# A change to a kernel

A Trainium2 kernel in raw Bass for eight cores. Each change is traced through the code before it is run; then its result is given, and at the end why.

## The inputs

From the reference program:

~~~python
D_MODEL = 1024
BATCH = 1
SEQ = 1024
DEPTH = 1
HG_HEADS = 4
HG_DK = 128
HG_DV = 128
HG_W = HG_HEADS * HG_DK
HG_VW = HG_HEADS * HG_DV
HG_CHUNK = 64
SB_HEADS = 8
SB_DH = 64
SB_W = SB_HEADS * SB_DH
DA_HEADS = 4
DA_DH = 64
DA_DV = 2 * DA_DH
DA_QK = DA_HEADS * 2 * DA_DH
DA_W = DA_HEADS * DA_DV
REL_BUCKETS = 32
REL_MAX_DIST = 128
D_FF = 2816
CONV_W = 3
Q_BLOCK = 128
N_BRANCH = 3
RMS_EPS = 1e-6
IN_SPLITS = (HG_W, HG_W, HG_VW, HG_VW,
             SB_W, SB_W, SB_W,
             DA_QK, DA_QK, DA_W,
             N_BRANCH * D_MODEL)
IN_WIDTH = sum(IN_SPLITS)
kernel_name = 'hybrid_hgrn2_stickbreak_diffattn_block'
_drawn_inputs = setup_inputs
def setup_inputs(seed: int = 0) -> dict:
    key = jax.random.key(seed)
    ks = jax.random.split(key, 18)
    def nrm(k, shape, scale):
        return jax.random.normal(k, shape, jnp.float32) * scale
    ff2 = 2 * D_FF
    return {
        'x': nrm(ks[0], (BATCH, SEQ, D_MODEL), 1.0),
        'attn_norm_w': 1.0 + nrm(ks[1], (DEPTH, D_MODEL), 0.05),
        'w_in': nrm(ks[2], (DEPTH, D_MODEL, IN_WIDTH), D_MODEL ** -0.5),
        'hgrn_lower_bounds': nrm(ks[3], (DEPTH, HG_W), 0.5),
        'hgrn_onorm_w': 1.0 + nrm(ks[4], (DEPTH, HG_DV), 0.05),
        'w_hgrn_out': nrm(ks[5], (DEPTH, HG_VW, D_MODEL), HG_VW ** -0.5),
        'w_sb_out': nrm(ks[6], (DEPTH, SB_W, D_MODEL), SB_W ** -0.5),
        'diff_lambda': nrm(ks[7], (DEPTH, 4, DA_DH), 0.1),
        'diff_onorm_w': 1.0 + nrm(ks[8], (DEPTH, DA_DV), 0.05),
        'w_diff_out': nrm(ks[9], (DEPTH, DA_W, D_MODEL), DA_W ** -0.5),
        'rel_bias': nrm(ks[10], (REL_BUCKETS, DA_HEADS), 0.5),
        'w_out': nrm(ks[11], (DEPTH, D_MODEL, D_MODEL), D_MODEL ** -0.5),
        'ffn_norm_w': 1.0 + nrm(ks[12], (DEPTH, D_MODEL), 0.05),
        'w_up': nrm(ks[13], (DEPTH, D_MODEL, ff2), D_MODEL ** -0.5),
        'conv_w': nrm(ks[14], (DEPTH, CONV_W, ff2), CONV_W ** -0.5),
        'conv_b': nrm(ks[15], (DEPTH, ff2), 0.01),
        'w_down': nrm(ks[16], (DEPTH, D_FF, D_MODEL), D_FF ** -0.5),
        'final_norm_w': 1.0 + nrm(ks[17], (D_MODEL,), 0.05),
    }
def setup_inputs(seed=0):
    import zlib
    import numpy as np
    out = dict(_drawn_inputs(seed))
    spreads = {}
    factors = {'hgrn_onorm_w': 3.697, 'conv_b': 8.0, 'diff_onorm_w': 3.813, 'ffn_norm_w': 3.15}
    for name, (base, spread) in spreads.items():
        noise = np.random.default_rng([zlib.crc32(name.encode()), seed]).standard_normal(out[name].shape)
        drawn = base * np.exp(spread * noise) if base else spread * noise
        out[name] = __import__('jax').numpy.asarray(drawn.astype(out[name].dtype))
    for name, factor in factors.items():
        out[name] = (out[name] * factor).astype(out[name].dtype)
    return out
~~~

## The kernel

This version passes the check below. Parts that the changes do not touch are left out, as marked.

~~~python
from contextlib import ExitStack
import math
import numpy as np
import concourse.bass as bass
from concourse import mybir
F32 = mybir.dt.float32
F32R = mybir.dt.float32r
I32 = mybir.dt.int32
ALU = mybir.AluOpType
ACT = mybir.ActivationFunctionType
AX = mybir.AxisListType
CORES = 8
P = 128
S = 1024
D = 1024
KT = D // P
HALF = 512
NT = S // P
HALO = 2
HALO_ROWS = 32
NQ = P + HALO
OWN = slice(HALO, NQ)
HEADS = 4
DH = 64
BT = 512 // P
LEVELS = 7
STEPS = LEVELS + 1
FT = 2816 // P
DOWN_LAG = 3
EPS = 1e-6
NEG = -1e30
CAUSAL = 3 * NEG
EXP_CAP = 40.0
QK_SCALE = DH ** -0.5
HG_SCALE = P ** -0.5
LAM_INIT = 0.8 - 0.6 * math.exp(0.0)
BUCKETS, MAX_DIST = 32, 128
# ... lines 38 to 45 left out
OWN_FIRST, OWN_BETWEEN = 4, 3
X_SLOT = (0, 1, 2, 3, 4, 2, 3, 0)
NORMS = (2, 3, 0, 4, 1, 5, 6, 7)
PAST = S - P
ASC = S + 1
DESC = 2 * P - 1
ROW = ASC + DESC
HG, SB, DA = range(3)
LEFT, RIGHT, BOTH = range(3)
W_IN = {"hq": 0, "hf": 4, "hv": 8, "hg": 12, "sq": 16, "sk": 20, "sv": 24, "dq": 28, "dk": 32, "dv": 36, "gate": 40}
SLOTS, LATE_SLOTS = 4, 3
RAW_SLOTS, W_RAW, K_RAW, V_RAW, A_RAW = 9, 8, 8, 1, 4
BANKS = 4
# ... lines 59 to 76 left out
    for kind, args in mlp_sequence():
# ... lines 78 to 80 left out
AT = {u: n for n, u in enumerate(UNITS)}
def own_after(q):
    units = [(kind, u) for kind in "QG" for u in range(4)]
    at = q - OWN_FIRST
# ... lines 85 to 97 left out
    add = lambda kind, args, unit, parts=KT: groups.append((kind, args, AT[unit], parts))
    values = lambda b, w: [add("V", (b, half, i), ("in", W_IN[w] + 2 * (half == RIGHT))) for half, i in value_order(b)]
    col = lambda w, u: ("in", W_IN[w] + u)
    for q in range(CHUNKS):
        for half in [half for half, i in value_order(HG) if i == q]:
            add("V", (HG, half, q), ("in", W_IN["hv"] + 2 * (half == RIGHT)), KT if q >= RAW_CHUNKS else 2 * KT)
        for kind, u in own_after(q):
# ... lines 105 to 133 left out
GROUPS = make_groups()
GROUP_AT = {(kind, args): g for g, (kind, args, _, _) in enumerate(GROUPS)}
def last_unit(g, part):
    kind, args, unit, parts = GROUPS[g]
    if kind == "V":
        b, half, i = args
# ... lines 140 to 142 left out
    if kind in ("F", "K"):
# ... lines 144 to 147 left out
def used_events():
    at = {AT["down", f]: ("down_ps", f + 1) for f in range(FT)}
# ... lines 150 to 153 left out
USED = used_events()
# ... lines 155 to 161 left out
LATE = SPLIT_OF[AT["down", 0]]
def before(i):
    size, first = (SLOTS, 0) if i < LATE else (LATE_SLOTS, LATE)
# ... lines 165 to 167 left out
def lo_by(i):
    return "dve" if i < SLOTS else "pool"
# ... lines 170 to 177 stand in the diff
    waiting, consumed = [], set()
    def parts_of(*names, together=1):
        out = []
        for first in range(0, len(names), together):
            block = names[first:first + together]
            counts = [1 if name[0] == "down" else GROUPS[GROUP_AT[name]][3] for name in block]
            for part, name in [(part, name) for part in range(counts[0]) for name in block]:
# ... lines 185 to 188 left out
                unit, count = (AT["down", name[1][0]], 1) if down else (GROUPS[g][2], last_unit(g, part))
# ... lines 190 to 192 left out
                at = state["split"]
# ... lines 194 to 205 left out
    def run(parts, between=()):
        between = list(between)
        for n, steps in enumerate(parts):
            while between and between[0][0] <= n:
                order.append(between.pop(0)[1])
            order.extend(steps)
        order.extend(step for _, step in between)
    def wide(steps):
        return [(at if at <= 16 else 16 + (at - 16) // 2 if at <= 112 else at - 48, step) for at, step in steps]
    values = lambda b: parts_of(*[("V", (b, half, i)) for half, i in value_order(b)])
# ... lines 216 to 223 left out
        at = lambda n, *steps: [(n, step) for step in steps]
# ... lines 225 to 265 left out
    run(values(SB), wide(
        [(3, ("hg_state", 2)), (20, ("hg_halo", 2)), (20, ("hg_turn", 3))] + levels[:1]
        + levels[1:2] + [(30, ("hg_state", 3))] + levels[2:4] + [(41, ("hg_halo", 3))] + levels[4:]))
    order.append(("sb_setup",))
# ... lines 270 to 277 stand in the diff
    da = [(4, ("da_bias",)), (5, ("da_halo", 0)), (4, ("da_halo_exp",)), (9, ("da_logits", 0, 0)), (3, ("da_halo_norm",)),
          (6, ("da_logits", 0, 1)), (4, ("da_exp", 0)), (6, ("da_halo", 1)), (10, ("da_comb", 0)), (18, ("da_turn", 0))]
# ... lines 280 to 299 left out
    run(mlp, [(len(mlp) - at, ("up_tail", 2 * FT + n)) for n, at in enumerate((3,))])
    order.append(("norm3",))
    assert not waiting
    return order
# ... lines 304 to 316 stand in the diff
    for at, step in enumerate(ORDER):
        step_at[step] = at
    group_end = {}
    for g, (_, _, unit, parts) in enumerate(GROUPS):
# ... lines 321 to 326 left out
    slot = 0
    free = []
    for count, at in ((RAW_SLOTS, lambda i: 0),
                      (W_RAW, lambda i: group_end[SPLITS[LATE - SLOTS + i // 2]]),
                      (K_RAW, lambda i: step_at["da_logits", HEADS - 1, 1]),
                      (V_RAW, lambda i: step_at["da_pv", HEADS - 1]),
                      (A_RAW, lambda i: step_at["evac", GROUP_AT["y", (DA, KT - 1)]])):
# ... lines 334 to 338 left out
        at, slot = min(free)
# ... lines 340 to 345 left out
PLACES, ISSUED_AT = make_places()
def product(eng, out, a_hi, a_lo, b_hi, b_lo, start, stop):
    eng.matmul(out, a_hi, b_hi, start=start, stop=False, skip_group_check=True)
    eng.matmul(out, a_hi, b_lo, start=False, stop=False, skip_group_check=True)
    return eng.matmul(out, a_lo, b_hi, start=False, stop=stop, skip_group_check=True)
def f32(ap):
    return ap.bitcast(F32)
def at_least(eng, sem, value):
    if value > 0:
        eng.wait_ge(sem, value)
# ... lines 356 to 359 left out
const_in rows_in sb_const_in done evacuated hi_act hi_pool lo_dve lo_pool
sq_ok sq_half sq_sum_ok xw_ok ss_ok ln_ok rstd_ok col_ps col_ln col_ok y_ok hT_hi hT_lo ones_ok own_ok own_in head_in0 head_in1 halo_in levels_in x_own_in final_in
v_hi values_out q_hi zeroed
sg_ok abs_ok exp_ok lnf_ok logf_ok tiny_ok scan_ok arg_ok hg_x krow_ps turned krow_ok
# ... lines 364 to 370 stand in the diff
c0_ok c1_ok silu_ok a_ok a_hi a_lo down_ps sq3_ok mean3_ok ln3_ok r3_ok yw3_ok y3_dve y3_act stored
"""
def program(nc, dram, out):
    with ExitStack() as outer:
# ... lines 375 to 377 left out
        bias_rows = nc.dram_tensor("bias_rows", [HEADS, ROW], F32).ap()
        def sb(ctx, name, shape, dt=F32):
            return ctx.enter_context(nc.sbuf_tensor(name, shape, dt))
# ... lines 381 to 387 left out
        ident = sb(stay, "ident", [P, P])
# ... lines 389 to 402 left out
        def filler(ctx, name, columns):
            sb(ctx, name, [P, columns])
        region_a, region_b = ExitStack(), ExitStack()
# ... lines 406 to 409 left out
        with ExitStack() as start:
# ... lines 411 to 414 left out
            hot = sb(start, "hot", [BUCKETS, ROW + HEADS])
            lam4 = sb(start, "lam4", [P, 4, DH])
        with ExitStack() as hg:
# ... lines 418 to 423 left out
            sg, later = oT[HG], oT[SB][:].rearrange("p h q -> p (h q)")
# ... lines 425 to 428 left out
            krow = sb(hg, "hg_krow", [1, P])
            levels = sb(hg, "hg_levels", [P, STEPS, P], I32)
# ... lines 431 to 447 stand in the diff
        da_q = sb(region_a, "da_q", [P, HEADS, 2, NQ], F32R)
        hq = sb(region_a, "da_hq", [P, HEADS, HALO_ROWS])
        bias = sb(region_a, "da_bias", [P, 2, S])
        bias_h = sb(region_a, "da_bias_h", [P, S])
# ... lines 452 to 461 left out
        flip = lg[:, 0, HALF:HALF + P]
        filler(region_a, "a_rest", 2 * KT * S - (2 * HEADS * NQ + HEADS * HALO_ROWS + 6 * S + NT * NQ
                                                 + NT * 8 + 3 * KT * NQ + 2 * HEADS * NQ + HEADS * P + 2 * NQ))
        filler(region_b, "v_kept", 2 * NT * 4 * P)
# ... lines 466 to 472 stand in the diff
        x2 = sb(region_b, "x2", [P, KT, NQ])
        sq2 = sb(region_b, "sq2", [P, KT, NQ])
        h2 = sb(region_b, "h2", [P, KT, NQ])
        c = sb(region_b, "c", [P, C_SLOTS, 2, P])
# ... lines 477 to 487 left out
        ps = [outer.enter_context(nc.psum_tensor(f"ps{i}", [P, 2 * HALF], F32)) for i in range(4)]
        bank = lambda b: ps[b // 2][:, (b % 2) * HALF:(b % 2 + 1) * HALF]
        T0, T1 = ps[2], ps[3]
        keys = lambda u: (k01, k23)[u // 2][:, u % 2]
        block = outer.enter_context(nc.Block())
        s = sem
        g_of = lambda kind, *args: GROUP_AT[kind, args]
# ... lines 495 to 498 left out
        xslot = lambda l: (hge[:, 0:HALF], hge[:, HALF:S], logf[:, 0:HALF])[l % 3]
        kq = logf[:, HALF:S]
# ... lines 501 to 506 stand in the diff
                if slot < count:
                    return tiles[:, slot]
                slot -= count
        def x_of(q):
            return xr[X_SLOT[q]][:]
        def x_loaded(eng, q):
            eng.wait_ge(x_in[X_SLOT[q]], 16 if q < X_SLOTS else 32)
        def raw_loaded(eng, n):
            eng.wait_ge(raw_in[n % IN_FLIGHT], 16 * (n // IN_FLIGHT + 1))
# ... lines 516 to 518 left out
        def out_wait(eng, g):
            count = sum(is_plain(n) == is_plain(g) for n in range(g + 1))
            eng.wait_ge(s["values_out" if is_plain(g) else "evacuated"], count)
        def used_wait(eng, n):
            signal, count = USED[n]
# ... lines 524 to 538 left out
        def _(sp):
# ... lines 540 to 585 left out
            for at, step in enumerate(ORDER):
# ... lines 587 to 589 left out
                elif kind == "rows":
                    sp.wait_ge(s["row_ok"], 3)
                    sp.dma_start(bias_rows, rowmask[:]).then_inc(s["rows_out"], 16)
                elif kind == "hg_gate":
                    sp.wait_ge(s["rows_out"], 16)
                    sp.wait_ge(s["hT_lo"], CHUNKS)
                    sp.dma_start(levels[:], dram["hg_levels"]).then_inc(s["levels_in"], 16)
# ... lines 597 to 609 stand in the diff
                        src = bias_rows[0, r % 2:r % 2 + PAST]
                        src = bass.AP(src.tensor, src.offset, [[ROW, HEADS], [1, PAST]])
                        sp.dma_start(bias_h[r:r + (HEADS - 1) * HALO_ROWS + 1:HALO_ROWS, P:S], src).then_inc(s["halo_in"], 16)
# ... lines 613 to 616 left out
                elif kind == "x_own":
                    sp.wait_ge(s["da_pv"], HEADS)
# ... lines 619 to 630 left out
        def _(pool):
            pool.memset(ones[:], 1.0).then_inc(s["ones_ok"], 1)
            def copy(out_ap, in_ap):
                return pool.tensor_scalar(out_ap, in_ap, 1.0, 0.0, ALU.mult, ALU.add)
# ... lines 635 to 647 left out
            for step in ORDER:
# ... lines 649 to 653 left out
                elif kind == "hg_gate":
# ... lines 655 to 659 left out
                    out_wait(pool, g_of("V", HG, RIGHT, 0))
                    copy(v_own[:], v_plain[:, 0, 0]).then_inc(s["zeroed"], 1)
                elif kind == "hg_diag":
                    pool.wait_ge(s["arg_ok"], HEADS)
# ... lines 664 to 686 stand in the diff
                    pool.memset(hq[:], 0.0)
                    pool.memset(bias_h[:, P:S], 0.0).then_inc(s["zeroed"], 1)
                    pool.memset(bias_h[:, 0:P], CAUSAL)
                elif kind == "da_bias":
                    pool.wait_ge(s["halo_in"], 16 * 5)
                    pool.tensor_tensor(bias_h[:, P:S], bias_h[:, P:S], pad[:, P:S], ALU.add).then_inc(s["pad_ok"], 1)
# ... lines 693 to 704 left out
        def _(act):
            act.preload_act_table_set(EXP_LN)
            def split_hi(n):
                if hi_by(n) == "act":
                    make_hi(act, n)
                    act.activation(ring(n, 0), raw_of(SPLITS[n]), ACT.Copy).then_inc(s["hi_act"], 1)
            def evacuate(g):
                kind, args = GROUPS[g][:2]
                ps_g = bank(g % BANKS)
                if kind == "V":
                    b, half, i = args
                    act.wait_ge(s["done"], g + 1)
# ... lines 717 to 723 stand in the diff
                        act.wait_ge(s["zeroed"], 2)
                    if b == HG and i < RAW_CHUNKS:
                        act.wait_ge(s["col_ok"], i + 1)
                        act.activation(v_plain[:, i, 0, cols], ps_g, ACT.Identity, scale=column[:, i:i + 1]).then_inc(s["values_out"], 1)
                    elif b != SB:
                        act.activation(v_plain[:, i, 0, cols], ps_g, ACT.Copy).then_inc(s["values_out"], 1)
                    else:
                        act.activation(v[:, i, 0, cols], ps_g, ACT.Copy).then_inc(s["v_hi"], 1)
# ... lines 732 to 745 stand in the diff
                    cols = slice(HALF * h, HALF * (h + 1))
                    act.wait_ge(s["done"], g + 1)
                    at_least(act, s["turned"], u)
                    act.activation(hge[:, cols], ps_g, ACT.Abs).then_inc(s["abs_ok"], 1)
                    act.wait_ge(s["abs_ok"], n + 1)
                    act.activation(hge[:, cols], hge[:, cols], ACT.Exp, scale=-1.0).then_inc(s["exp_ok"], 1)
                    act.wait_ge(s["exp_ok"], n + 1)
                    act.activation(hge[:, cols], hge[:, cols], ACT.Ln, bias=1.0).then_inc(s["lnf_ok"], 1)
                    if h == 1:
                        out_wait(act, g)
                        act.activation(f128[:, u:u + 1], logf[:, P:P + 1], ACT.Exp).then_inc(s["tiny_ok"], 1)
                        act.activation(k128[:, u:u + 1], hge[:, P:P + 1], ACT.Exp, scale=-1.0).then_inc(s["tiny_ok"], 1)
# ... lines 758 to 773 stand in the diff
                    act.wait_ge(s["zeroed"], 4)
                    act.activation(da_q[:, u, 0], ps_g[:, 0:NQ], ACT.Copy, scale=QK_SCALE)
                    for h in range(2):
                        rows = slice(DH * h, DH * (h + 1))
                        act.activation(hq[rows, u, HALO * h:HALO * (h + 1)], ps_g[rows, 0:HALO], ACT.Copy,
                                       scale=QK_SCALE).then_inc(s["q_hi"], 1)
                elif kind == "out":
                    d = args[0]
                    out_wait(act, g)
# ... lines 783 to 785 left out
            def up(n):
                if n < 2 * FT:
# ... lines 788 to 792 left out
                    act.activation(c[:, f % C_SLOTS, i], bank(g % BANKS)[:, OWN], ACT.Identity, bias=taps[:, 3:4],
                                   scale=taps[:, 2:3]).then_inc(s["c0_ok"], 1)
# ... lines 795 to 802 left out
            def finish(b, part):
# ... lines 804 to 820 left out
                for i in range(2):
                    act.activation(r[:, 2 * i:2 * i + 2], bank(4 + i)[:, 0:2 * NQ].rearrange("p (h q) -> p h q", h=2), ACT.Ln,
                                   bias=eps, scale=1.0 / P).then_inc(s["fin_ln"], 1)
# ... lines 824 to 846 stand in the diff
                        act.activation(oT[SB][rows, u], bank(7)[rows, cols], ACT.Copy).then_inc(s["so_hi"], 1)
            for step in ORDER:
                kind, args = step[0], step[1:]
                if kind == "hi":
# ... lines 851 to 977 left out
        def _(dve):
# ... lines 979 to 983 left out
            def evacuate(g):
                kind, args = GROUPS[g][:2]
                ps_g = bank(g % BANKS)
                if is_plain(g):
                    return
                if kind == "V" or kind == "K":
                    dve.wait_ge(s["v_hi"], HI_GROUPS.index(g) + 1)
                    if kind == "V":
                        b, half, i = args
                        cols = value_cols(half)
                        dst, src, ps_g = v[:, i, 1, cols], v[:, i, 0, cols], ps_g[:, 0:cols.stop - cols.start]
# ... lines 995 to 1002 stand in the diff
                elif kind == "up":
                    up(2 * args[0] + args[1])
                else:
                    dve.wait_ge(s["done"], g + 1)
                    if kind == "Q":
                        queries(g, *args)
                    elif kind == "G":
                        dve.tensor_copy(sg[:, args[1]], ps_g[:, 0:NQ]).then_inc(s["evacuated"], 1)
                    elif kind == "gate":
                        dve.tensor_copy(sig[:, args[0]], ps_g[:, 0:NQ]).then_inc(s["evacuated"], 1)
                    elif kind == "y":
                        merge(g, *args)
                    else:
# ... lines 1016 to 1019 left out
                        dve.tensor_tensor(x2[:, d], ps_g[:, 0:NQ], x_own[:, d], ALU.add).then_inc(s["evacuated"], 1)
            def queries(g, b, u):
                ps_g = bank(g % BANKS)
                if b == HG:
# ... lines 1024 to 1037 stand in the diff
            def log_gates(g, u, h):
                n = 2 * u + h
                ps_g = bank(g % BANKS)
                cols = slice(HALF * h, HALF * (h + 1))
# ... lines 1042 to 1044 left out
                dve.scalar_tensor_tensor(out=logf[:, cols], in0=ps_g, scalar=0.0, in1=hge[:, cols], op0=ALU.min,
                                         op1=ALU.subtract).then_inc(s["logf_ok"], 1)
# ... lines 1047 to 1068 left out
                dve.tensor_tensor(target, banks, sig[:, 2 * p:2 * p + 2], ALU.mult).then_inc(s["evacuated"], 2)
# ... lines 1070 to 1125 left out
            def finish(b, part):
# ... lines 1127 to 1135 left out
                if b == HG:
                    dve.wait_ge(s["sg_ok"], 1)
                    dve.tensor_tensor(r, r, sg[:], ALU.mult).then_inc(s["fin_rg"], 1)
                    dve.wait_ge(s["fin_rg"], 1)
# ... lines 1140 to 1163 stand in the diff
                dve.wait_ge(s["mx_ok"], u + 1)
                dve.tensor_scalar(nm, mx, -1.0, None, ALU.mult).then_inc(s["nm_ok"], 1)
            def difference(u):
# ... lines 1167 to 1170 left out
                dve.tensor_tensor(rl, rs[:, 1:2], neg_lam, ALU.mult).then_inc(s["comb_ok"], 1)
# ... lines 1172 to 1305 left out
        def _(pe):
            def own_product(g, n, kt, moving, first, last):
                return pe.matmul(bank(g % BANKS)[:, 0:NQ], raw_of(n)[:, kt], moving, start=first, stop=last, skip_group_check=True)
            def raw_values(g, part):
# ... lines 1310 to 1314 left out
                return pe.matmul(bank(g % BANKS)[:, cols], x_of(q)[:, k], raw_of(unit)[:, k], start=k == 0, stop=k == KT - 1,
                                 skip_group_check=True)
            def part_of(g, part):
                kind, args, n, parts = GROUPS[g]
                first, last = part == 0, part == parts - 1
                ps_g = bank(g % BANKS)
# ... lines 1321 to 1325 left out
                elif first:
                    if is_split(n):
                        split_wait_all(SPLIT_OF[n] + (0 if kind != "V" else 3 if args[1] == BOTH else 1))
                    else:
                        raw_loaded(pe, n)
                if kind == "V" and args[0] == HG and args[2] < RAW_CHUNKS:
                    pass
                elif kind == "V":
# ... lines 1334 to 1340 stand in the diff
                    mm = product(pe, ps_g[:, 0:tiles * P], hT[:, part, 0, rows], hT[:, part, 1, rows], w_hi, w_lo, first, last)
                elif kind in "FK":
                    cols = slice(HALF * args[-1], HALF * (args[-1] + 1))
                    mm = product(pe, ps_g, ring(SPLIT_OF[n], 0)[:, part], ring(SPLIT_OF[n], 1)[:, part], hT[:, part, 0, cols],
# ... lines 1345 to 1368 left out
            def down(f):
# ... lines 1370 to 1373 left out
                for half in range(2):
                    cols = slice(HALF * half, HALF * (half + 1))
                    w_hi, w_lo = (flat(ring(n, part))[:, cols] for part in range(2))
                    mm = product(pe, T1[:, cols], a_hl[:, f, 0], a_hl[:, f, 1], w_hi, w_lo, False, last)
                    if half == 1 or last:
                        mm.then_inc(s["down_ps"], 1)
            def split_wait_all(n):
# ... lines 1381 to 1432 stand in the diff
                if kind == "mm":
                    part_of(*args)
                elif kind == "down":
                    down(*args)
                elif kind == "column":
# ... lines 1438 to 1440 left out
                    for i in range(PARTIAL):
                        mm = pe.matmul(bank(6 + q)[:, 0:1], sq[:, q, i], ones[:, 0:1], start=i == 0, stop=i == PARTIAL - 1,
                                       skip_group_check=True)
# ... lines 1444 to 1575 left out
                elif kind == "da_pv":
# ... lines 1577 to 1583 left out
                    for j in range(NT):
                        mm = pe.matmul(bank(6)[:, 0:NQ], v_plain[:, j, 0, cols], wT[:, j], start=j == 0, stop=j == NT - 1,
                                       skip_group_check=True)
                    mm.then_inc(s["da_pv"], 1)
                elif kind == "norm2":
# ... lines 1589 to 1593 left out
                    for d in range(KT):
                        pe.matmul(T1[:, P * d:P * (d + 1)], x2[:, d, OWN], ident[:], start=P * d % HALF == 0, stop=False,
                                  skip_group_check=True)
def host_constants():
    i = np.arange(P)
    key, query = i[:, None], i[None, :]
# ... lines 1600 to 1611 stand in the diff
    scaled = np.log(np.maximum(n, 1).astype(np.float32) / exact) / math.log(MAX_DIST / exact)
    large = np.minimum(exact + (scaled * (BUCKETS - exact)).astype(np.int32), BUCKETS - 1)
    bucket = np.where(n < exact, n, large)
    hot = (np.arange(BUCKETS)[:, None] == bucket[None, :]).astype(np.float32)
# ... lines 1616 to 1622 left out
    pick = np.zeros((P, 2 * HEADS), np.float32)
    for u in range(HEADS):
        for h in range(2):
# ... lines 1626 to 1632 stand in the diff
    return w.reshape(r // P, P, c // P, P).transpose(2, 1, 0, 3)
# ... lines 1634 to 1656 left out
    for core in range(CORES):
        first = P * core
        earlier = x[:first][::-1]
        rows = np.concatenate([x[first:first + P], earlier, np.zeros((PAST - first, D), x.dtype)])
        own = np.concatenate([rows[P:P + HALO][::-1], rows[:P]])
# ... lines 1662 to 1667 left out
    dram = {n: nc.dram_tensor("in_" + n, v.shape, mybir.dt.from_np(v.dtype), kind="ExternalInput").ap()
            for n, v in maps[0].items()}
# ... lines 1670 to 1672 left out
    own = [r.results[core]["out0"] for core in range(CORES)]
    return np.ascontiguousarray(np.concatenate(own))[None]
~~~

## The check

Each version is built for the chip and then run in the instruction-level simulator with its race detector on. The run must end, and the outputs must be finite and agree with the reference within bounds. A version can fail by a data race, a semaphore race, a deadlock, NaN or inf, wrong values, a read of memory that it has not written, or a refusal by the build. The simulator fills memory that was never written with NaN and refuses most reads of bytes that still belong to an earlier tile. The race detector takes semaphore waits and drains, with what follows from them, as order. Queue order serves between TensorE's matmuls and transposes, except in the row-tile case below; on another engine it does not order a compute instruction's write after an earlier compute instruction's read, whatever the distance. It also counts as data races, when nothing orders them, two engines on one PSUM bank and 32-partition quadrant, reads included; two matmuls from different row tiles of one tiling mode into one bank and quadrant; and two Pool instructions in which different Q7 cores both read or both write the same 16 partitions, the cores being counted from each operand's start partition. A wait on an engine's compute instruction covers its earlier compute instructions. Most reads of SBUF or PSUM bytes last written under another tensor's name are refused, padding included.

## Change 1, to the kernel above

~~~diff
--- before.py
+++ after.py
@@ -170,8 +170,18 @@
 def count_to(by, engine, i):
     return sum(by(m) == engine for m in range(i + 1))
 def is_plain(g):
-    return GROUPS[g][0] == "V" and GROUPS[g][1][0] != SB
+    kind, args = GROUPS[g][:2]
+    return (kind == "V" and args[0] != SB) or (kind == "K" and args[0] == SB)
 HI_GROUPS = [g for g, group in enumerate(GROUPS) if group[0] in "VK" and not is_plain(g)]
+def key_rows(j):
+    if j in (0, NT - 1):
+        return slice(P * j, P * (j + 1))
+    first = P + 2 * P * ((j - 1) // 2) + (j - 1) % 2
+    return slice(first, first + 2 * P - 1, 2)
+def tiles_in(k):
+    return len(SB_BLOCKS[k % NB])
+def paired(k):
+    return sum(tiles_in(n) == 2 for n in range(k + 1))
 def make_order():
     order = []
     state = {"split": 0, "used": 0, "part": 0, "hi": 0}
@@ -270,8 +280,8 @@
     run(parts_of(("Q", (SB, 0)), ("K", (SB, 0, 0)), ("K", (SB, 0, 1))))
     for u in range(1, 4):
         run(parts_of(("K", (SB, u, 0)), ("Q", (SB, u)), ("K", (SB, u, 1))),
-            [(at, ("sb", NT * (u - 1) + j)) for j, at in enumerate((2, 5, 8, 10, 16, 18, 20, 22) if u == 1 else (2, 4, 6, 9, 15, 18, 20, 22))])
-    run(values(DA), [(7 + 4 * j, ("sb", NT * 3 + j)) for j in range(NT + SB_TAIL)])
+            [(at, ("sb", NB * (u - 1) + b)) for b, at in enumerate((2, 6, 11, 17, 21))])
+    run(values(DA), [(at, ("sb", NB * 3 + b)) for b, at in enumerate((5, 14, 23, 31, 39, 46, 52, 58, 64, 70))])
     run(parts_of(*[("K", (DA, u, h)) for u in range(4) for h in range(2)]))
     order.append(("da_load",))
     run(parts_of(*[("Q", (DA, u)) for u in range(4)]))
@@ -304,13 +314,15 @@
 HI_GAP = 3
 DA_FIRST, DA_REST = 24, 24
 LO_LAG = 8
+SB_BLOCKS = ((0,), (1, 2), (3, 4), (5, 6), (7,))
+NB = len(SB_BLOCKS)
+SB_STEPS = HEADS * NB
+MASKED = 2
 TRI, REST, W_EXP, W_LO, PV = 2, 3, 3, 4, 5
-SB_TAIL = PV
 SIG_TILES = ((0, 2 * KT), (2 * KT, 3 * KT))
 NZ, NE, NS, NW = 5, 2, 3, 3
 C_SLOTS = 4
 SILU_LAG, A_LAG, A_HI_LAG, A_LO_LAG = 1, 1, 2, 2
-MASK_COLS = 5 * P + 4 * NQ
 ORDER = make_order()
 def make_places():
     step_at = {}
@@ -364,7 +376,7 @@
 xT_ok state_ps s129_ok s128_ok halo_ps kq_ok step_ps lev_d lev_e lev_x keep_ok
 qe_e qe_ok inter_ps intra_ps o_ok
 fin_sq fin_ss fin_ln fin_r fin_rg fin_o
-mask_ok z_ok zc_ok cap_ok e_ok l_ok sp_ok sp_hi sp_lo tri_ok rest_ok sarg_ok w_ok w_hi w_lo pv_ok so_hi
+mask_ok z_ok zc_dve zc_act cap_ok e_ok l_ok sp_ok both_ok near_ok sp_hi sp_lo tri_ok rest_ok sarg_ok w_ok w_hi w_lo pv_ok so_hi
 row_ps row_ok rows_out lam_step flip_ps bias_own pad_ok lg_ps lg_ok mx_ok nm_ok p_ok comb_ok w_ready
 halo_turned halo_copied halo_put da_turned wT_act wT_dve da_pv da_o
 sig_ok m_sum sq2_ok ss2_ok ln2_ok r2_ok h2_ok
@@ -431,17 +443,19 @@
             by_head = lambda ap: ap.rearrange("p (h t) -> p h t", h=HEADS)
             score = by_head(suffix[:, 0:HALF])
             hg_o = by_head(hge[:, 0:HEADS * NQ])
-        q_bd = sb(region_b, "sb_q", [P, 2, 2, 2 * NQ], F32R)
+        q_sb = sb(region_b, "sb_q", [P, 2, NQ])
         masks = sb(region_b, "sb_masks", [P, 5, P], F32R)
-        negmask = sb(region_b, "sb_negmask", [P, 2, 2 * NQ], F32R)
+        negmask = sb(region_b, "sb_negmask", [P, 3, NQ])
+        with ExitStack() as scratch:
+            k_sb = sb(scratch, "k_sb", [P, 2, S])
+            zc = sb(scratch, "sb_zc", [P, NZ, 2, 2 * NQ])
+            e = sb(scratch, "sb_e", [P, NE, 2, 2 * NQ])
+            sp_hl = sb(scratch, "sb_sp", [P, NS, 2, 2 * NQ], F32R)
+            w_hl = sb(scratch, "sb_w", [P, NW, 2, 2, 2 * NQ], F32R)
+        with ExitStack() as scratch:
+            sb(scratch, "below_masks", [P, 2 * S])
+            mask_raw = sb(scratch, "sb_mask_raw", [P, 5, P])
         k01 = sb(region_b, "k01", [P, 2, 2, S], F32R)
-        with ExitStack() as scratch:
-            zc = sb(scratch, "sb_zc", [P, NZ, 2 * NQ])
-            e = sb(scratch, "sb_e", [P, NE, 2 * NQ])
-            sp_hl = sb(scratch, "sb_sp", [P, NS, 2, 2 * NQ], F32R)
-            w_hl = sb(scratch, "sb_w", [P, NW, 2, 2 * NQ], F32R)
-        with ExitStack() as scratch:
-            mask_raw = sb(scratch, "sb_mask_raw", [P, MASK_COLS])
         k23 = sb(region_b, "k23", [P, 2, 2, S], F32R)
         region_b.close()
         region_a.close()
@@ -466,7 +480,7 @@
         pad = sb(region_b, "da_pad", [P, S])
         m = sb(region_b, "m", [P, KT, NQ])
         region_b.close()
-        filler(region_b, "below_k", 2 * NT * 4 * P + 2 * 2 * 2 * NQ + 5 * P + 2 * 2 * NQ)
+        filler(region_b, "below_k", 2 * NT * 4 * P + 2 * NQ + 5 * P + 3 * NQ)
         raw_k = sb(region_b, "raw_k", [P, K_RAW, KT, P])
         region_b.close()
         x_own = sb(region_b, "x_own", [P, KT, NQ])
@@ -501,6 +515,20 @@
         flat = lambda ap: ap.rearrange("p c t -> p (c t)")
         def ring(i, part):
             return W[:, i % SLOTS, part] if i < LATE else W_late[:, (i - LATE) % LATE_SLOTS, part]
+        def last_use(eng, k):
+            if k % NB < NB - 1:
+                eng.wait_ge(s["rest_ok"], sum(n % NB < NB - 1 for n in range(k + 1)))
+            else:
+                eng.wait_ge(s["tri_ok"], k + 1)
+        def of_tiles(ap, k):
+            return ap[:, 0:tiles_in(k)]
+        def logits(k):
+            n = tiles_in(k)
+            return T0.rearrange("p (h n) -> p h n", h=2)[:, :, 0:n * NQ].rearrange("p h (t q) -> p t h q", t=n)
+        def logits_wait(eng, k):
+            masked = k % NB < MASKED
+            count = sum((n % NB < MASKED) == masked for n in range(k + 1))
+            eng.wait_ge(s["zc_dve" if masked else "zc_act"], count)
         def raw_of(n):
             slot = PLACES[n]
             for tiles, count in ((raw, RAW_SLOTS), (raw_w, W_RAW), (raw_k, K_RAW), (raw_v, V_RAW), (raw_a, A_RAW)):
@@ -597,13 +625,14 @@
                 elif kind == "sb_setup":
                     sp.wait_ge(s["fin_o"], 1)
                     sp.dma_start(mask_raw[:], dram["sb_masks"]).then_inc(s["sb_const_in"], 16)
+                    sp.dma_start(negmask[:], dram["sb_neg"]).then_inc(s["sb_const_in"], 16)
                 elif kind == "da_load":
                     sp.wait_ge(s["done"], past_k)
                     src = bias_rows[0, ASC:ASC + P]
                     src = bass.AP(src.tensor, src.offset, [[1, P], [ROW, HEADS], [1, P]])
                     sp.dma_start(hankel, src).then_inc(s["own_in"], 16)
                     sp.dma_start(flip, dram["flip"]).then_inc(s["own_in"], 16)
-                    sp.wait_ge(s["pv_ok"], HEADS * NT)
+                    sp.wait_ge(s["pv_ok"], SB_STEPS)
                     sp.dma_start(pad[:], dram["pad"]).then_inc(s["halo_in"], 16)
                     sp.wait_ge(s["zeroed"], 4)
                     for r in range(4):
@@ -664,23 +693,26 @@
                     pool.memset(suffix[:, 0:HALF], 0.0).then_inc(s["zeroed"], 1)
                 elif kind == "sb_setup":
                     pool.wait_ge(s["fin_o"], 1)
-                    pool.memset(f32(q_bd[:]), 0.0)
-                    pool.wait_ge(s["sb_const_in"], 16)
-                    copy(masks[:], mask_raw[:, 0:5 * P].rearrange("p (n t) -> p n t", n=5))
-                    copy(negmask[:], mask_raw[:, 5 * P:MASK_COLS].rearrange("p (n t) -> p n t", n=2)).then_inc(s["mask_ok"], 1)
+                    pool.wait_ge(s["sb_const_in"], 32)
+                    copy(masks[:], mask_raw[:]).then_inc(s["mask_ok"], 1)
                 elif kind == "sb":
                     k = args[0]
                     i = k - W_EXP
-                    if 0 <= i < HEADS * NT:
+                    if 0 <= i < SB_STEPS:
                         pool.wait_ge(s["w_ok"], i + 1)
                         at_least(pool, s["pv_ok"], i - NW + 1)
-                        copy(w_hl[:, i % NW, 0], zc[:, i % NZ]).then_inc(s["w_hi"], 1)
-                    if k < HEADS * NT:
+                        copy(of_tiles(w_hl[:, i % NW, 0], i), of_tiles(zc[:, i % NZ], i)).then_inc(s["w_hi"], 1)
+                    if k < SB_STEPS:
                         pool.wait_ge(s["sp_ok"], k + 1)
-                        at_least(pool, s["rest_ok"], k - NS + 1)
-                        copy(sp_hl[:, k % NS, 0], e[:, k % NE]).then_inc(s["sp_hi"], 1)
+                        total = e[:, k % NE, tiles_in(k) - 1]
+                        if tiles_in(k) == 2:
+                            pool.tensor_tensor(total, total, e[:, k % NE, 0], ALU.add).then_inc(s["both_ok"], 1)
+                            pool.wait_ge(s["both_ok"], paired(k))
+                        if k >= NS:
+                            last_use(pool, k - NS)
+                        copy(sp_hl[:, k % NS, 0], total).then_inc(s["sp_hi"], 1)
                         pool.wait_ge(s["sp_hi"], k + 1)
-                        pool.tensor_tensor(sp_hl[:, k % NS, 1], e[:, k % NE], f32(sp_hl[:, k % NS, 0]),
+                        pool.tensor_tensor(sp_hl[:, k % NS, 1], total, f32(sp_hl[:, k % NS, 0]),
                                            ALU.subtract).then_inc(s["sp_lo"], 1)
                 elif kind == "da_load":
                     pool.wait_ge(s["done"], past_k)
@@ -717,7 +749,7 @@
                     if b == SB and (half, i) in ((LEFT, 0), (BOTH, 2)):
                         act.wait_ge(s["state_ps"], 2 if half == LEFT else HEADS)
                     if b == DA and i == 0:
-                        act.wait_ge(s["pv_ok"], 2 * NT if half == LEFT else HEADS * NT)
+                        act.wait_ge(s["pv_ok"], 2 * NB if half == LEFT else SB_STEPS)
                     cols = value_cols(half)
                     ps_g = ps_g[:, 0:cols.stop - cols.start]
                     if b == SB and i == 0 and half == LEFT:
@@ -732,14 +764,14 @@
                 elif kind == "K":
                     b, u, h = args
                     act.wait_ge(s["done"], g + 1)
+                    cols = slice(HALF * h, HALF * (h + 1))
                     if b == SB:
                         act.wait_ge(s["fin_o"], 1)
-                        at_least(act, s["z_ok"], NT * (u - 1))
+                        at_least(act, s["z_ok"], NB * (u - 1))
+                        act.activation(k_sb[:, u % 2, cols], ps_g, ACT.Copy).then_inc(s["values_out"], 1)
                     else:
-                        act.wait_ge(s["pv_ok"], HEADS * NT)
-                    cols = slice(HALF * h, HALF * (h + 1))
-                    slot = k01[:, u % 2] if b == SB else keys(u)
-                    act.activation(slot[:, 0, cols], ps_g, ACT.Copy).then_inc(s["v_hi"], 1)
+                        act.wait_ge(s["pv_ok"], SB_STEPS)
+                        act.activation(keys(u)[:, 0, cols], ps_g, ACT.Copy).then_inc(s["v_hi"], 1)
                 elif kind == "F":
                     u, h = args
                     n = 2 * u + h
@@ -758,16 +790,6 @@
                         act.wait_ge(s["arg_ok"], u + 1)
                         act.activation(key4[:, u], hge[:, 0:P], ACT.Exp)
                         act.activation(hge[:, P:S], hge[:, P:S], ACT.Exp).then_inc(s["hg_x"], 1)
-                elif kind == "Q" and args[0] == SB:
-                    u = args[1]
-                    act.wait_ge(s["done"], g + 1)
-                    if u == 0:
-                        act.wait_ge(s["mask_ok"], 1)
-                    at_least(act, s["z_ok"], NT * (u - 1))
-                    for h in range(2):
-                        rows, cols = slice(DH * h, DH * (h + 1)), slice(NQ * h, NQ * (h + 1))
-                        act.activation(q_bd[rows, u % 2, 0, cols], ps_g[rows, 0:NQ], ACT.Copy,
-                                       scale=QK_SCALE).then_inc(s["q_hi"], 1)
                 elif kind == "Q" and args[0] == DA:
                     u = args[1]
                     act.wait_ge(s["done"], g + 1)
@@ -824,23 +846,25 @@
                 act.wait_ge(s["fin_ln"], 2 * n)
                 act.activation(r, r, ACT.Exp, scale=-0.5).then_inc(s["fin_r"], 1)
             def stick(k):
-                K = HEADS * NT
-                if k < K:
+                if k < SB_STEPS and k % NB >= MASKED:
                     act.wait_ge(s["z_ok"], k + 1)
                     at_least(act, s["w_lo"], k - NZ + 1)
-                    act.activation(zc[:, k % NZ], bank(4 + k % 2)[:, 0:2 * NQ], ACT.Copy).then_inc(s["zc_ok"], 1)
+                    out = of_tiles(zc[:, k % NZ], k).rearrange("p t (h q) -> p t h q", h=2)
+                    act.activation(out, logits(k), ACT.Copy).then_inc(s["zc_act"], 1)
                 i = k - W_EXP
-                if 0 <= i < K:
+                if 0 <= i < SB_STEPS:
                     act.wait_ge(s["sarg_ok"], i + 1)
-                    act.activation(zc[:, i % NZ], zc[:, i % NZ], ACT.Exp).then_inc(s["w_ok"], 1)
-                if k < K:
+                    w = of_tiles(zc[:, i % NZ], i)
+                    act.activation(w, w, ACT.Exp).then_inc(s["w_ok"], 1)
+                if k < SB_STEPS:
                     act.wait_ge(s["cap_ok"], k + 1)
-                    act.activation(e[:, k % NE], e[:, k % NE], ACT.Exp).then_inc(s["e_ok"], 1)
+                    e_k = of_tiles(e[:, k % NE], k)
+                    act.activation(e_k, e_k, ACT.Exp).then_inc(s["e_ok"], 1)
                     act.wait_ge(s["e_ok"], k + 1)
-                    act.activation(e[:, k % NE], e[:, k % NE], ACT.Ln, bias=1.0).then_inc(s["l_ok"], 1)
+                    act.activation(e_k, e_k, ACT.Ln, bias=1.0).then_inc(s["l_ok"], 1)
                 i = k - PV
-                if i >= 0 and i % NT == NT - 1:
-                    u = i // NT
+                if i >= 0 and i % NB == NB - 1:
+                    u = i // NB
                     act.wait_ge(s["pv_ok"], i + 1)
                     for h in range(2):
                         rows, cols = slice(DH * h, DH * (h + 1)), slice(NQ * h, NQ * (h + 1))
@@ -995,8 +1019,7 @@
                     else:
                         b, u, h = args
                         cols = slice(HALF * h, HALF * (h + 1))
-                        slot = k01[:, u % 2] if b == SB else keys(u)
-                        dst, src = slot[:, 1, cols], slot[:, 0, cols]
+                        dst, src = keys(u)[:, 1, cols], keys(u)[:, 0, cols]
                     dve.tensor_tensor(dst, ps_g, f32(src), ALU.subtract).then_inc(s["evacuated"], 1)
                 elif kind == "F":
                     log_gates(g, *args)
@@ -1024,14 +1047,11 @@
                     dve.tensor_scalar(q4[:, u], ps_g[:, OWN], HG_SCALE, None, ALU.mult)
                     dve.tensor_scalar(q_halo[:, u], ps_g[:, 0:HALO], HG_SCALE, None, ALU.mult).then_inc(s["evacuated"], 1)
                 elif b == SB:
+                    dve.wait_ge(s["fin_o"], 1)
+                    at_least(dve, s["z_ok"], NB * (u - 1))
+                    dve.tensor_scalar(q_sb[:, u % 2], ps_g[:, 0:NQ], QK_SCALE, None, ALU.mult).then_inc(s["evacuated"], 1)
+                else:
                     dve.wait_ge(s["q_hi"], 2 * u + 2)
-                    for h in range(2):
-                        rows, cols = slice(DH * h, DH * (h + 1)), slice(NQ * h, NQ * (h + 1))
-                        lo = dve.scalar_tensor_tensor(out=q_bd[rows, u % 2, 1, cols], in0=ps_g[rows, 0:NQ], scalar=QK_SCALE,
-                                                      in1=f32(q_bd[rows, u % 2, 0, cols]), op0=ALU.mult, op1=ALU.subtract)
-                    lo.then_inc(s["evacuated"], 1)
-                else:
-                    dve.wait_ge(s["q_hi"], 8 + 2 * u + 2)
                     lo = dve.scalar_tensor_tensor(out=da_q[:, u, 1], in0=ps_g[:, 0:NQ], scalar=QK_SCALE, in1=f32(da_q[:, u, 0]),
                                                   op0=ALU.mult, op1=ALU.subtract)
                     lo.then_inc(s["evacuated"], 1)
@@ -1140,24 +1160,37 @@
                 onorm = hg_onorm if b == HG else da_onorm
                 dve.scalar_tensor_tensor(out=oT[b][:], in0=o, scalar=onorm, in1=r, op0=ALU.mult, op1=ALU.mult).then_inc(s["fin_o"], 1)
             def stick(k):
-                K = HEADS * NT
-                if k < K:
-                    dve.wait_ge(s["zc_ok"], k + 1)
+                if k < SB_STEPS:
+                    z, e_k = of_tiles(zc[:, k % NZ], k), of_tiles(e[:, k % NE], k)
+                    if k % NB < MASKED:
+                        dve.wait_ge(s["z_ok"], k + 1)
+                        dve.wait_ge(s["sb_const_in"], 32)
+                        at_least(dve, s["w_lo"], k - NZ + 1)
+                        n = tiles_in(k)
+                        mask = negmask[:, k % NB:k % NB + n].rearrange("p t (o q) -> p t o q", o=1).to_broadcast([P, n, 2, NQ])
+                        dve.tensor_tensor(z.rearrange("p t (h q) -> p t h q", h=2), logits(k), mask, ALU.add).then_inc(s["zc_dve"], 1)
+                    logits_wait(dve, k)
                     at_least(dve, s["sp_lo"], k - NE + 1)
-                    dve.tensor_scalar(e[:, k % NE], zc[:, k % NZ], EXP_CAP, None, ALU.min).then_inc(s["cap_ok"], 1)
+                    dve.tensor_scalar(e_k, z, EXP_CAP, None, ALU.min).then_inc(s["cap_ok"], 1)
+                i = k - TRI + 1
+                if 0 <= i < SB_STEPS and tiles_in(i) == 2:
+                    dve.wait_ge(s["both_ok"], paired(i))
+                    dve.tensor_tensor(zc[:, i % NZ], zc[:, i % NZ], e[:, i % NE], ALU.subtract).then_inc(s["near_ok"], 1)
                 i = k - TRI
-                if 0 <= i < K:
+                if 0 <= i < SB_STEPS:
                     dve.wait_ge(s["tri_ok"], i + 1)
-                    dve.tensor_tensor(zc[:, i % NZ], zc[:, i % NZ], bank(6)[:, 0:2 * NQ],
-                                      ALU.subtract).then_inc(s["sarg_ok"], 1)
+                    at_least(dve, s["near_ok"], paired(i))
+                    z_i = of_tiles(zc[:, i % NZ], i)
+                    later = bank(6)[:, 0:2 * NQ].rearrange("p (o n) -> p o n", o=1).to_broadcast([P, tiles_in(i), 2 * NQ])
+                    dve.tensor_tensor(z_i, z_i, later, ALU.subtract).then_inc(s["sarg_ok"], 1)
                 i = k - W_LO
-                if 0 <= i < K:
+                if 0 <= i < SB_STEPS:
                     dve.wait_ge(s["w_hi"], i + 1)
-                    dve.tensor_tensor(w_hl[:, i % NW, 1], zc[:, i % NZ], f32(w_hl[:, i % NW, 0]),
-                                      ALU.subtract).then_inc(s["w_lo"], 1)
-                if k < K:
+                    hi, lo = (of_tiles(w_hl[:, i % NW, part], i) for part in range(2))
+                    dve.tensor_tensor(lo, of_tiles(zc[:, i % NZ], i), f32(hi), ALU.subtract).then_inc(s["w_lo"], 1)
+                if k < SB_STEPS:
                     dve.wait_ge(s["l_ok"], k + 1)
-                    dve.tensor_tensor(e[:, k % NE], e[:, k % NE], zc[:, k % NZ], ALU.max).then_inc(s["sp_ok"], 1)
+                    dve.tensor_tensor(e_k, e_k, z, ALU.max).then_inc(s["sp_ok"], 1)
             def negate_max(u):
                 dve.wait_ge(s["lg_ok"], 1 + 4 * u + 4)
                 dve.tensor_tensor(mx, half_mx[:, 0], half_mx[:, 1], ALU.max).then_inc(s["mx_ok"], 1)
@@ -1334,7 +1367,7 @@
                     b, half, i = args
                     if b == HG and first:
                         pe.wait_ge(s["hT_lo"], normed(i))
-                    rows = slice(P * i, P * (i + 1))
+                    rows = key_rows(i) if b == SB else slice(P * i, P * (i + 1))
                     slot = SPLIT_OF[n] % SLOTS
                     tiles = 4 if half == BOTH else 2
                     w_hi, w_lo = (W[:, slot:slot + tiles, w, part] for w in range(2))
@@ -1381,52 +1414,55 @@
                 for k in ({n, n - 1} if n else {n}):
                     split_wait(pe, k)
             def stick(k):
-                K = HEADS * NT
-                if k < K:
-                    u, j = divmod(k, NT)
-                    if j == 0:
+                if k < SB_STEPS:
+                    u, b = divmod(k, NB)
+                    if b == 0:
                         out_wait(pe, g_of("Q", SB, u))
-                        pe.wait_ge(s["mask_ok"], 1)
                         out_wait(pe, g_of("K", SB, u, 0))
-                    if j == NT // 2:
+                    if b == NB // 2:
                         out_wait(pe, g_of("K", SB, u, 1))
-                    at_least(pe, s["zc_ok"], k - 1)
-                    if k < 2:
+                    if k == 0:
                         pe.wait_ge(s["fin_ln"], 2)
-                    z, k_u, tile = bank(4 + k % 2)[:, 0:2 * NQ], k01[:, u % 2], slice(P * j, P * (j + 1))
-                    mm = product(pe, z, k_u[:, 0, tile], k_u[:, 1, tile], q_bd[:, u % 2, 0], q_bd[:, u % 2, 1], True, j > 1)
-                    if j < 2:
-                        mm = pe.matmul(z, masks[:, 0], negmask[:, j], start=False, stop=True, skip_group_check=True)
+                    else:
+                        logits_wait(pe, k - 1)
+                    for n, j in enumerate(SB_BLOCKS[b]):
+                        for h in range(2):
+                            rows = slice(DH * h, DH * (h + 1))
+                            mm = pe.matmul(bank(4 + h)[:, NQ * n:NQ * (n + 1)], k_sb[rows, u % 2, key_rows(j)], q_sb[rows, u % 2],
+                                           start=True, stop=True, skip_group_check=True)
                     mm.then_inc(s["z_ok"], 1)
-                later, total = bank(6)[:, 0:2 * NQ], None
+                later = bank(6)[:, 0:2 * NQ]
                 i = k - REST
-                if 0 <= i < K:
-                    j = i % NT
+                if 0 <= i < SB_STEPS and i % NB < NB - 1:
                     pe.wait_ge(s["sarg_ok"], i + 1)
                     for part in range(2):
-                        mm = pe.matmul(later, masks[:, 2 if j == 0 else 4], sp_hl[:, i % NS, part], start=False,
-                                       stop=(j == NT - 1), skip_group_check=True)
+                        mm = pe.matmul(later, masks[:, 1 if i % NB == 0 else 3], sp_hl[:, i % NS, part], start=False, stop=False,
+                                       skip_group_check=True)
                     mm.then_inc(s["rest_ok"], 1)
                 i = k - TRI
-                if 0 <= i < K:
-                    j = i % NT
+                if 0 <= i < SB_STEPS:
+                    b = i % NB
                     pe.wait_ge(s["sp_lo"], i + 1)
                     if i == 0:
                         pe.wait_ge(s["o_ok"], 3)
+                        pe.wait_ge(s["mask_ok"], 1)
+                    if b == 0:
+                        at_least(pe, s["sarg_ok"], i)
                     for part in range(2):
-                        mm = pe.matmul(later, masks[:, 1 if j == 0 else 3], sp_hl[:, i % NS, part],
-                                       start=(j == 0 and part == 0), stop=False, skip_group_check=True)
+                        mm = pe.matmul(later, masks[:, (0, 2, 2, 2, 4)[b]], sp_hl[:, i % NS, part], start=b == 0 and part == 0,
+                                       stop=b == NB - 1 and part == 1, skip_group_check=True)
                     mm.then_inc(s["tri_ok"], 1)
                 i = k - PV
                 if i >= 0:
-                    u, j = divmod(i, NT)
+                    u, b = divmod(i, NB)
                     pe.wait_ge(s["w_lo"], i + 1)
-                    if j == 0:
+                    if b == 0:
                         at_least(pe, s["so_hi"], 2 * u)
                         out_wait(pe, g_of("V", SB, *((BOTH, NT - 1) if u < 2 else (RIGHT, 1))))
                     cols = slice(P * u, P * (u + 1))
-                    mm = product(pe, bank(7)[:, 0:2 * NQ], v[:, j, 0, cols], v[:, j, 1, cols], w_hl[:, i % NW, 0],
-                                 w_hl[:, i % NW, 1], j == 0, j == NT - 1)
+                    for n, j in enumerate(SB_BLOCKS[b]):
+                        mm = product(pe, bank(7)[:, 0:2 * NQ], v[:, j, 0, cols], v[:, j, 1, cols], w_hl[:, i % NW, 0, n],
+                                     w_hl[:, i % NW, 1, n], j == 0, j == NT - 1)
                     mm.then_inc(s["pv_ok"], 1)
             for step in ORDER:
                 kind, args = step[0], step[1:]
@@ -1600,12 +1636,13 @@
     eye = np.eye(P, dtype=np.float32)
     own = (key >= query).astype(np.float32)
     past = (key <= query).astype(np.float32)
-    neg = np.zeros((P, 2, 2, NQ), np.float32)
-    neg[:, 0, :, 0:HALO] = NEG
-    neg[:, 0, :, HALO:] = np.where(key >= query, NEG, 0)[:, None]
-    neg[0:2, 1, :, 0] = NEG
-    neg[0:1, 1, :, 1] = NEG
-    sb = np.concatenate([eye, own, 1 - own, past, 1 - past, neg.reshape(P, -1)], axis=1).astype(np.float32)
+    strict = (key < query).astype(np.float32)
+    neg = np.zeros((P, 3, NQ), np.float32)
+    neg[:, 0, 0:HALO] = NEG
+    neg[:, 0, HALO:] = np.where(key >= query, NEG, 0)
+    neg[0, 1, 0:HALO] = NEG
+    neg[0, 2, 0] = NEG
+    sb = np.stack([own, 1 - own, strict, 1 - strict, past], axis=1).astype(np.float32)
     dist = np.concatenate([np.arange(-1, S), np.arange(P - 1, -P, -1)])
     n = np.maximum(dist, 0)
     exact = BUCKETS // 2
@@ -1626,7 +1663,7 @@
             for i in range(HALO):
                 sel[HALO_ROWS * u + HALO * h + i, h] = 1
                 pick[HALO_ROWS * u + HALO * h + i, HEADS * i + u] = 1
-    return {"ident": eye, "flip": np.ascontiguousarray(eye[::-1]), "sb_masks": np.ascontiguousarray(sb), "hot": hot,
+    return {"ident": eye, "flip": np.ascontiguousarray(eye[::-1]), "sb_masks": sb, "sb_neg": neg, "hot": hot,
             "row_mask": row_mask, "hg_levels": level, "sel": np.concatenate([sel, pick], axis=1)}
 def col_tiles(w):
     r, c = w.shape
~~~

### Trace

1. Hunks in order.
 - `is_plain` now includes SB keys, so their evacuations count on `values_out`. `key_rows` interleaves keys, and `SB_BLOCKS` gives 5 blocks per head pair.
 - `make_order`: "sb" steps at new places, 20 + 5 of them.
 - Constants: `SB_STEPS`=20, `MASKED`=2; lags and `NE`=2, `NZ`=5 unchanged.
 - Semaphores: `zc_dve`, `zc_act`, `both_ok` and `near_ok` are new; `zc_ok` is gone.
 - SBUF: `q_sb`, `negmask`, `k_sb`, wider `zc`, `e`, `w_hl`; `mask_raw` over `zc`; `k01` over `k_sb` and `zc`.
 - Helpers `last_use`, `of_tiles`, `logits`, `logits_wait`.
 - SP: second DMA on `sb_const_in`. Pool: pair sum. ACT: key copy, `stick`. DVE: query copy, `stick` with `near`. PE: K=64 logits into banks 4 and 5, masks renumbered. Host: five masks and `neg`.

2. `is_plain`. ACT increments `values_out` once per SB key group, and `out_wait` counts plain groups up to g. The DVE returns on plain groups, and `HI_GROUPS` excludes them. Only DA queries now raise `q_hi` in the printed lines, two each, so `2 * u + 2` is right.

3. Mathematics. Tile 1 holds keys 128, 130, …; tile 2 holds 129, 131, …. The Pool makes `e[:, slot, 1]` equal sp0+sp1. `near` subtracts sp0 from the near tile and sp0+sp1 from the far one; mask 2 (`key < query`) then adds earlier pairs. REST uses mask 3, the complement, so both together total the pair. Block 0 uses masks 0 and 1, and block 4 uses mask 4, inclusive. `neg[0, 1, 0:HALO]` and `neg[0, 2, 0]` mask keys 128 and 129 for halo query 0 and key 128 for halo query 1, as the removed constant did. Values agree.

4. PE logits. Head h uses rows 64h..64h+63 and bank 4+h, so different row tiles never share a bank. The second tile's `start=True` clears bits rather than data, as the Trainium skill's PSUM page states, and the first tile is already complete. 260 columns fit in 512. Before overwriting, `logits_wait(pe, k - 1)` covers the reader of step k-1; earlier readers follow by induction. Each instruction has at most one PSUM tensor input.

5. Bank 6. The DVE reads it for step i after `tri_ok` i+1. REST(i) waits `sarg_ok` i+1, and TRI of a new head pair waits `at_least(pe, s["sarg_ok"], i)`. Lags: REST(k-3) needs a DVE action of step k-1 and TRI(k-2) a Pool action of step k-2, so no cycle appears.

6. Overlay of `mask_raw`. `below_masks` and `k_sb` are both 2·S floats, so `mask_raw` lies on `zc` slots 0 and 1. Can DVE's first `zc` write precede the Pool's read? DVE waits `z_ok` and `sb_const_in`, and the direct `mask_ok` wait moved to TRI. PE reaches "sb" 0 two parts into K(SB,1,0), whose weight split is a later Pool lo (`lo_by` gives "pool" for i ≥ 4). If that lo follows `sb_setup` in ORDER, its wait covers the mask copy. The placing lines are left out, so this stays open but plausible.

7. Later overlays. DA keys over `k_sb`, `zc`, `e`, `sp_hl` and `w_hl` wait `pv_ok` 20, behind the last `w_lo`, hence behind all of that pipeline. The scratch top moves from 11236 to 11658 floats above `v`: 1688 bytes. The total cannot be formed.

8. `sp_hl` reuse: `last_use` waits REST for inner blocks, TRI for the last one; both are the final readers. `w_hl` hi reuse waits `pv_ok`; `w_lo` follows `w_hi`, so it inherits that. `zc` reuse waits `w_lo`.

9. `e` reuse, two slots. The cap at step k writes slot k%2 after `at_least(dve, s["sp_lo"], k - NE + 1)`, meaning the Pool has finished step k-2. Previously the Pool was the last reader. Now the DVE adds one: `dve.tensor_tensor(zc[:, i % NZ], zc[:, i % NZ], e[:, i % NE], ALU.subtract).then_inc(s["near_ok"], 1)`, at step i+1. Is that read finished before cap(i+2)?

10. By hand, DVE step 2: `logits_wait` (`zc_act` ≥ 1), `sp_lo` ≥ 1, cap(2) into slot 0. Then near(1): wait `both_ok` ≥ 1, read `e` slot 1, both tiles. Then sarg(0): wait `tri_ok` 1, with `near_ok` ≥ paired(0) = 0, which is no wait. Then `l_ok` 3 and sp(2).
 DVE step 3: block 3 is not masked; `logits_wait` wants `zc_act` ≥ 2; `sp_lo` ≥ 2; cap(3) writes `e` slot 1, both tiles. The `near_ok` ≥ 1 wait comes only later in step 3, before sarg(1).

11. Could another wait carry the order?
 - `sp_lo` 2 is Pool step 1, hanging on `sp_ok` 2 from DVE step 1, before near(1).
 - `l_ok` 3 hangs on cap(2), which is issued before near(1).
 - `zc_act` 2 hangs on ACT's copy at step 3, ahead of any `sarg_ok` wait: ACT's first such wait is in step 3 after that copy. It needs `z_ok` 4.
 - PE's z(3) waits `zc_act` 1; PE's first `sarg_ok` wait is REST(0), after z(3).
 - `tri_ok` 1 hangs on `sp_lo` 1.
 - Between the steps (parts 11 to 17) lie Q(SB,1) and K(SB,1,1) parts. In the printed lines, Q(SB,1)'s evacuation waits `done`, `fin_o`, and `z_ok` at 0; none follows near(1).
 Nothing printed that cap(3) waits on, directly or through another engine, hangs on an increment issued at or after near(1).

12. Is queue order enough? The check does not let DVE queue order put a write after an earlier read, whatever the distance. The Trainium skill's VectorE page describes a pipeline flush per op but also says it is not a data-visibility fence, so it supplies no semaphore order here. The pair near(1) read / cap(3) write on `e` slot 1 is unordered, and the pattern recurs for other paired blocks, such as near(2) against cap(4).

13. Remaining places. `to_broadcast` on `negmask` and bank 6 gives four-dimension and three-dimension operands, legal in count. `T0.rearrange` is called on the tensor itself rather than on `T0[:]`; whether the handle offers it is not shown. The Pool pair sum updates `total` in place, elementwise on its own partitions, and `both_ok` is waited before reuse.

14. Ranking. The `e` slot race is present in every order the printed waits allow and is met at DVE step 3 of the first head pair. The `mask_raw` overlay is only possible and would be the same class; the build question is unsupported either way. The forecast is a data race on `e` between `near` and the next cap into that slot.

Verdict before the run: it fails with a data race (chance of passing: 11 in 100).

### Result

The version failed with a data race.

~~~text
RaceCondition: Single-core race (core 0)
WRITE(sb_zc) without proper synchronization with prior op READ(sb_mask_raw) which is Pool instruction #34, but this WRITE is only synchronized with Pool instructions through #33.
Prior Instruction I-604 :  PL TensorScalarPtr wait:S[sb_const_in]>=32 out=[dt.float32r@sb_masks_set:[[640, 128], [1, 640]]] in=[dt.float32@sb_mask_raw_set:[[640, 128], [1, 640]], 1, 0] op0=AluOpType.mult reverse0=False op1=AluOpType.add reverse1=False apply_transpose=False is_tensor_scalar_addr=False is_scalar_tensor_tensor=False is_tensor_tensor_scan=False negate_second_output=False  update:S[mask_ok]++1
Current Instruction I-2149 : DVE TensorTensor wait:S[sb_const_in]>=32 out=[dt.float32@sb_zc_set:[[2600, 128], [1, 260]]] in=[dt.float32@ps2_set:[[1024, 128], [512, 2], [1, 130]], dt.float32@sb_negmask_set:[[390, 128], [130, 1], [0, 2], [1, 130]]] op=AluOpType.add  update:S[zc_dve]++1
~~~

## Trying a fix

Pool #34 copies `mask_raw` into `masks` and raises `mask_ok`; the DVE write into `sb_zc` is ordered only through Pool #33. Step 6 left this open. Both fillers are 2*S floats, so the 640 floats of `mask_raw` cover `zc` slot 0 and 120 floats of slot 1. `sb_const_in` proves that the DMA landed, not that the Pool has read it. The change moved PE's `mask_ok` wait from before the logits to TRI, after the DVE's first write. The DVE must wait for `mask_ok` itself; that leaves the logits free to start early. The same kind of missing order stands in `e`, as steps 9 to 12 found: cap(k) overwrites the slot that near(k-2) reads. It needs `near_ok` up to `paired(k - NE)`.

~~~diff
--- before.py
+++ after.py
@@ -1166,4 +1166,5 @@
                         dve.wait_ge(s["z_ok"], k + 1)
                         dve.wait_ge(s["sb_const_in"], 32)
+                        dve.wait_ge(s["mask_ok"], 1)
                         at_least(dve, s["w_lo"], k - NZ + 1)
                         n = tiles_in(k)
@@ -1172,4 +1173,5 @@
                     logits_wait(dve, k)
                     at_least(dve, s["sp_lo"], k - NE + 1)
+                    at_least(dve, s["near_ok"], paired(k - NE))
                     dve.tensor_scalar(e_k, z, EXP_CAP, None, ALU.min).then_inc(s["cap_ok"], 1)
                 i = k - TRI + 1
~~~

`mask_ok` 1 puts the Pool copy before both DVE writes over `mask_raw`, and `sb_setup` precedes the first "sb" step, so no cycle arises. `paired(k - NE)` is 0 for the first two steps; afterwards it counts only `near` instructions issued by step k-1, so the DVE never waits for its own future. The other slot reuses hold when recounted. Left-out lines, the early overlays and the late "sb" placements may still hide a second fault. Chance of passing: 77 in 100.

The patched version failed with a data race.

~~~text
RaceCondition: Single-core race (core 0)
WRITE(m) without proper synchronization with prior op WRITE(raw_k) that updates raw_in6 to 112, but this WRITE only waited on raw_in6 >= 96. The prior op is SDMA packets on HWDGE queue of SP (qSPDynamicHW) engines 0,1,2,3,4,5,6,7,8,9,10,11,12,13,14,15 (#106 on engine 0).
Prior Instruction I-312 :  SP DMACopy wait:S[raw_in6]>=96 out=[dt.float32@raw_k_set:[[8192, 128], [1, 1024]]] in=[dt.float32@in_weights_set+10223616:[[1024, 128], [1, 1024]]] queue=qSPDynamicHW mode=Copy oob_is_err=True cce_op=AluOpType.bypass single_packet=False ant_dge_precooked=True  update:S[raw_in6]+=16
Current Instruction I-2621 : DVE TensorTensor out=[dt.float32@m_set+260:[[1040, 128], [1, 260]]] in=[dt.float32@ps1_set:[[1024, 128], [512, 2], [1, 130]], dt.float32@sig_set+260:[[3120, 128], [1, 260]]] op=AluOpType.mult  update:S[evacuated]+=2
~~~

### A second try, on top of the first

The run gets past both fixed spots: the first fault is gone, and one it hid shows. SP's DMA, which brings `raw_in6` to 112, writes a `raw_k` slot; the DVE then writes `m` after only 96. Counted in floats without padding, `pad` and `m` follow `v_kept`'s 8192, so `m` spans 9216 to 10256. The change cut `below_k` from 10392 to 9482, so `raw_k`'s first slot now reaches under `m`; `m_set+260`, from 9476 to 9736, meets it. A wait would not save weights still to be read. The two need separate bytes. Restoring 10392 clears `m` and puts `raw_k` where the passing kernel had it; it ends at 18584, below the scratch top at 19850.

~~~diff
--- before.py
+++ after.py
@@ -481,5 +481,5 @@
         m = sb(region_b, "m", [P, KT, NQ])
         region_b.close()
-        filler(region_b, "below_k", 2 * NT * 4 * P + 2 * NQ + 5 * P + 3 * NQ)
+        filler(region_b, "below_k", 2 * NT * 4 * P + 2 * 2 * 2 * NQ + 5 * P + 2 * 2 * NQ)
         raw_k = sb(region_b, "raw_k", [P, K_RAW, KT, P])
         region_b.close()
~~~

`raw_k` starts 136 floats past the end of `m`, so neither can overwrite the other, and the region needs no more space. Its last slot again lies over `w_hl`, whose final reader is PE's PV, ahead of the last `da_logits` that frees these slots. The new risk is `m` over the lowered `k01`: the merge likely follows all `da_logits` through PE's `done`, but those placing lines are left out. Another hidden fault may remain. Chance of passing: 80 in 100.

The patched version passed the check.

The run confirms the three edits together; none was tested alone, the `near_ok` line included, and the patched version was not run on a chip. They order the DVE's first writes over `mask_raw` after the Pool's read, move `raw_k` off the bytes of `m`, and give up only the lower start of `raw_k`. In the first try, "The DVE must wait for `mask_ok` itself" is too strong: a PE wait before the logits also carries it, through `z_ok`. "Both fillers" is loose too: `below_masks` is a filler, while `k_sb` holds keys; both are 2*S floats. "weights still to be read" guesses at left-out lines.

## Why change 1 failed

The rule, from the check: a compute instruction's write must be ordered, by semaphore waits or drains and what follows from them, after an earlier compute instruction's read of the same bytes, whatever the tensors are called. Between compute instructions, queue order alone serves only between TensorE's matmuls and transposes, except in the check's row-tile case. The end of the mask DMA lets the Pool copy start and says nothing of its end. In the earlier kernel PE waited for `mask_ok` before its first logits, so `z_ok` carried that order to ACT's `zc` write.

The second fault falls under the same check for two writes. A DMA's write counts as finished for another engine at its full semaphore count, and waiting for an earlier count alone leaves the later DMA open. Before the change no wait was needed between `raw_k` and `m`, because the old `below_k` filler kept their bytes apart.

A chip is exposed too: the Trainium skill's architecture page calls unsynchronised access by two engines a real hazard. Corrupted masks were not run.

The trace in hindsight. The outcome was reached by a wrong cause: steps 9 to 12 decided on `e`, but the reported pair is `mask_raw` against `zc`. Step 6 named that pair, then left it on an unprinted Pool lo as "open but plausible". The message settles this: no wait ahead of the DVE's write carried the Pool's read.

Step 14 is false in "The `mask_raw` overlay is only possible". The reported write is also met earlier, at DVE step 0, ahead of "met at DVE step 3".

The `e` race was never run to a report, and left-out lines may already order that pair. The patched version orders it in either case: `paired(k - NE)` gives paired(1) = 1 for cap(3), so near(1) has finished.

Steps 1 and 7 pass over the changed `below_k` filler. It puts the start of `raw_k` 1290 floats past `v_kept`, inside `m`, which covers floats 1024 to 2063 past it; in the earlier kernel `raw_k` started 2200 past, clear of `m`. The run of the first try reported this overlap, and the patched version removes it by restoring the earlier start.

Step 13's doubt about `T0.rearrange` is settled: the DVE instruction in the first message was built with that operand.

To carry over. When a change moves or removes a semaphore wait, list the overlaid buffers whose last read that wait covered, and find the wait, or the chain of waits, that still orders the first write under the new name after that read. When it changes a filler, recount what the tensor above it now overlaps.
